# A change to a kernel

A Trainium2 kernel in Tile for eight cores. Each change is traced through the code before it is run; then its result is given, and at the end why.

## The inputs

From the reference program:

~~~python
D_MODEL = 1024
BATCH = 1
SEQ = 512
DEPTH = 2
CHUNK = 64
MIX_WIDTH = D_MODEL
SSM_WIDTH = MIX_WIDTH // 2
SSM_GROUP_CH = 16
SSM_GROUPS = SSM_WIDTH // SSM_GROUP_CH
SSM_STATE = 64
DT_MIN = 1e-3
DT_MAX = 1e-1
ATTN_WIDTH = MIX_WIDTH - SSM_WIDTH
HEAD_DIM = 64
N_HEADS = ATTN_WIDTH // HEAD_DIM
Q_BLOCK = 128
IN_WIDTH = SSM_WIDTH + 3 * ATTN_WIDTH + N_HEADS
PEER_HEADS = 8
PEER_N_KEYS = 128
PEER_EXPERTS = PEER_N_KEYS * PEER_N_KEYS
PEER_TOPK = 16
PEER_QUERY_DIM = 128
PEER_HALF = PEER_QUERY_DIM // 2
PEER_BLOCK = 128
RMS_EPS = 1e-6
kernel_name = "hybrid_s5_fox_peer_trunk"
~~~

The reference program's inputs, by name, type and shape, before any split over the cores:

~~~text
x: bfloat16 [1, 512, 1024]
norm1_g: bfloat16 [2, 1024]
w_in: bfloat16 [2, 1024, 2056]
ssm_lambda_re: bfloat16 [2, 32, 64]
ssm_lambda_im: bfloat16 [2, 32, 64]
ssm_log_dt: bfloat16 [2, 32]
ssm_b_re: bfloat16 [2, 32, 64, 16]
ssm_b_im: bfloat16 [2, 32, 64, 16]
ssm_c_re: bfloat16 [2, 32, 16, 64]
ssm_c_im: bfloat16 [2, 32, 16, 64]
ssm_d: bfloat16 [2, 32, 16]
ssm_w_glu: bfloat16 [2, 512, 512]
ssm_b_glu: bfloat16 [2, 512]
fox_b_f: bfloat16 [2, 8]
g_ssm_out: bfloat16 [2, 512]
g_attn_out: bfloat16 [2, 512]
w_o: bfloat16 [2, 1024, 1024]
norm2_g: bfloat16 [2, 1024]
peer_w_q: bfloat16 [2, 1024, 1024]
peer_keys: bfloat16 [2, 8, 2, 128, 64]
peer_u: bfloat16 [2, 16384, 1024]
peer_v: bfloat16 [2, 16384, 1024]
norm_f: bfloat16 [1024]
~~~

## The kernel

This version passes the check below. Parts that the changes do not touch are left out, as marked.

~~~python
import math
import concourse.bass as bass
from concourse import mybir
F32 = mybir.dt.float32
BF = mybir.dt.bfloat16
U32 = mybir.dt.uint32
ALU = mybir.AluOpType
ACTF = mybir.ActivationFunctionType
AX = mybir.AxisListType
RG = [list(range(8))]
EPS = 1e-6
NEG = -1e30
MAGIC = 12582912.0
TWO_PI_LO = 6.2831850
def input_shard_spec():
    m = ("core_a", "core_b", "hbm")
    return {
        "x": (None, m, None),
        "ssm_lambda_re": (None, m, None),
        "ssm_lambda_im": (None, m, None),
        "ssm_log_dt": (None, m),
        "ssm_b_re": (None, m, None, None),
# ... lines 23 to 30 left out
def kernel(tc, ins, outs):
    nc = tc.nc
    V, S, G, T = nc.vector, nc.scalar, nc.gpsimd, nc.tensor
    out = outs[0]
    from contextlib import ExitStack
    with ExitStack() as es:
        const = es.enter_context(tc.sbuf_pool(name="const", bufs=1))
        wts = es.enter_context(tc.sbuf_pool(name="wts", bufs=1))
        ssm = es.enter_context(tc.sbuf_pool(name="ssm", bufs=1))
        big = es.enter_context(tc.sbuf_pool(name="big", bufs=1))
        pmm = es.enter_context(tc.psum_pool(name="pmm", bufs=4))
        ptr = es.enter_context(tc.psum_pool(name="ptr", bufs=2))
        pac = es.enter_context(tc.psum_pool(name="pac", bufs=1))
        def mm_t(name="mm"):
            return pmm.tile([128, 512], F32, tag="mm", name=name)
        def tr_t(dtype, name="tr"):
            return ptr.tile([128, 512 if dtype == F32 else 1024], dtype, tag="tr", name=name)
        def ac_t(name="ac"):
            return pac.tile([128, 1024], F32, tag="ac", name=name)
        def gather(dst, src, pat, kind="rearrange"):
            pairs = list(zip(dst, src, pat))
            with tc.collective(replica_groups=RG, shared_outs=[d[:] for d in dst], sems=1) as cc:
                (sem,) = cc.sems
                tot = 0
                for d, s_, p_ in pairs:
                    tot += cc.remote_dma_broadcast_einops(d[:], s_[:], remote_sem=sem, **{kind: p_})
                cc.wait_inc(sem, tot, acquire=[d[:] for d in dst])
        pid = nc.sync.partition_id()
        identf = const.tile([128, 128], F32, name="identf")
        G.memset(identf[:], 1.0)
        G.affine_select(identf[:], identf[:], pattern=[[-1, 128]], compare_op=ALU.is_equal, fill=0.0, base=0, channel_multiplier=1)
        identb = const.tile([128, 128], BF, name="identb")
        V.tensor_copy(identb[:], identf[:])
        iota_n = const.tile([128, 128], BF, name="iota_n")
        G.iota(iota_n[:], pattern=[[1, 128]], base=0, channel_multiplier=0, allow_small_or_imprecise_dtypes=True)
        cmask = const.tile([128, 128], F32, name="cmask")
        G.memset(cmask[:], 0.0)
        G.affine_select(cmask[:], cmask[:], pattern=[[-1, 128]], compare_op=ALU.is_ge, fill=NEG, base=0, channel_multiplier=1)
        neghalf = const.tile([128, 1], F32, name="neghalf")
        G.memset(neghalf[:], -0.5)
        ones_c = const.tile([128, 1], F32, name="ones_c")
        G.memset(ones_c[:], 1.0)
        ones_b = const.tile([1, 128], BF, name="ones_b")
        G.memset(ones_b[:], 1.0)
        sg = const.tile([128, 1], F32, name="sg")
        G.memset(sg[0:64, :], 1.0)
        G.memset(sg[64:128, :], -1.0)
        selb = const.tile([128, 4, 64], BF, name="selb")
        G.memset(selb[:], 0.0)
        sel1 = const.tile([128, 16], F32, name="sel1")
# ... lines 81 to 83 left out
        wpl = const.tile([128, 4, 240], BF, name="wpl")
# ... lines 85 to 87 left out
        h = big.tile([64, 1024], F32, name="h0", tag="h", bufs=2)
        xb = const.tile([64, 1024], BF, name="xb")
        nc.sync.dma_start(out=xb[:], in_=ins["x"][0, :, :])
        V.tensor_copy(h[:], xb[:])
        grow = const.tile([48, 128], BF, name="grow")
# ... lines 93 to 99 left out
        gains = const.tile([128, 48], F32, name="gains")
        V.tensor_copy(gains[:], gp[:, 0:48])
        fb = const.tile([128, 2], BF, name="fb")
        nc.sync.dma_start(out=fb[64:65, :], in_=ins["fox_b_f"][:].rearrange("l o -> o l"))
        fbf = const.tile([128, 2], F32, name="fbf")
        V.tensor_copy(fbf[64:65, :], fb[64:65, :])
        COS = ssm.tile([128, 8, 64], F32, name="COS")
        SIN = ssm.tile([128, 8, 64], F32, name="SIN")
        SSIN = ssm.tile([128, 8, 64], F32, name="SSIN")
        DEC = ssm.tile([128, 8, 64], F32, name="DEC")
        MT = ssm.tile([128, 8, 128], F32, name="MT")
        Q1 = ssm.tile([128, 8, 8, 16], F32, name="Q1")
        Q2 = ssm.tile([128, 8, 8, 16], F32, name="Q2")
        WT = ssm.tile([128, 8, 128], F32, name="WT")
        WT2 = ssm.tile([128, 8, 128], F32, name="WT2")
        with tc.sbuf_pool(name="pre", bufs=1) as pre:
            lam = pre.tile([8, 2, 128], BF, name="lam")
# ... lines 117 to 119 left out
            dd = pre.tile([8, 16], BF, name="dd")
            nc.sync.dma_start(out=dd[:], in_=ins["ssm_d"][:].rearrange("l g h -> (l g) h"))
            dd8 = pre.tile([8, 8, 16], BF, name="dd8")
            V.tensor_copy(dd8[:], dd[:].unsqueeze(1).to_broadcast([8, 8, 16]))
            ldt = pre.tile([128, 8], BF, name="ldt")
            nc.sync.dma_start(out=ldt[:], in_=ins["ssm_log_dt"][:].rearrange("l g -> (l g)").unsqueeze(0).to_broadcast([128, 8]))
            X1b = pre.tile([128, 8, 16], BF, name="X1b")
            X2b = pre.tile([128, 8, 16], BF, name="X2b")
# ... lines 128 to 130 left out
            CN = pre.tile([64, 2, 2, 2, 64], BF, name="CN")
# ... lines 132 to 140 left out
            lrli = pre.tile([128, 24], F32, name="lrli")
            V.tensor_copy(lrli[:], pp[:, 0:24])
            lr, li, dcol = lrli[:, 0:8], lrli[:, 8:16], lrli[:, 16:24]
            CT1 = pre.tile([128, 8, 16], F32, name="CT1")
            CT2 = pre.tile([128, 8, 16], F32, name="CT2")
# ... lines 146 to 152 left out
            X1 = pre.tile([128, 8, 16], F32, name="X1")
            X2 = pre.tile([128, 8, 16], F32, name="X2")
            V.tensor_copy(X1[:], X1b[:])
            V.tensor_copy(X2[:], X2b[:])
            dt = pre.tile([128, 8], F32, name="dt")
            S.activation(dt[:], ldt[:], ACTF.Exp)
            lrd = pre.tile([128, 8], F32, name="lrd")
            V.tensor_tensor(lrd[:], lr, dt[:], op=ALU.mult)
            tu = pre.tile([128, 8], F32, name="tu")
            V.tensor_tensor(tu[:], li, dt[:], op=ALU.mult)
            V.tensor_scalar(tu[:], tu[:], 1.0 / (2 * math.pi), None, op0=ALU.mult)
            def frac(dst, src, shape):
                t = pre.tile(shape, F32, tag="fr%d" % len(shape), name="fr")
                V.tensor_scalar(t[:], src, MAGIC, MAGIC, op0=ALU.add, op1=ALU.subtract)
                V.tensor_tensor(dst, src, t[:], op=ALU.subtract)
            frac(tu[:], tu[:], [128, 8])
            ix = pre.tile([128, 81], F32, name="ix")
# ... lines 170 to 173 left out
            t8 = pre.tile([128, 8], F32, name="t8")
            V.tensor_scalar(t8[:], tu[:], 8.0, None, op0=ALU.mult)
            frac(t8[:], t8[:], [128, 8])
            ang = pre.tile([128, 2, 8, 81], F32, name="ang")
            def outer(dst, vec, lo, hi):
                n = hi - lo
                V.tensor_tensor(dst, vec.unsqueeze(2).to_broadcast([128, 8, n]), ix[:, lo:hi].unsqueeze(1).to_broadcast([128, 8, n]), op=ALU.mult)
# ... lines 181 to 186 left out
            mag = pre.tile([128, 8, 17], F32, name="mag")
# ... lines 188 to 194 left out
            Pi = pre.tile([128, 8, 17], F32, name="Pi")
            Pr = pre.tile([128, 8, 17], F32, name="Pr")
            V.tensor_tensor(Pi[:], mag[:], ang[:, 0, :, 0:17], op=ALU.mult)
            V.tensor_tensor(Pr[:], mag[:], ang[:, 1, :, 0:17], op=ALU.mult)
            sPi = pre.tile([128, 8, 17], F32, name="sPi")
            V.tensor_scalar(sPi[:], Pi[:], sg[:, 0:1], None, op0=ALU.mult)
            sc = pre.tile([128, 8, 8], F32, name="sc")
# ... lines 202 to 218 left out
            Bb1 = pre.tile([128, 8, 16], F32, name="Bb1")
            Bb2 = pre.tile([128, 8, 16], F32, name="Bb2")
            tb = pre.tile([128, 8, 16], F32, name="tb")
# ... lines 222 to 227 left out
            Vp = pre.tile([128, 8, 15, 16], F32, name="Vp")
            G.memset(Vp[:], 0.0)
            tq = pre.tile([128, 8, 8, 16], F32, name="tq")
            SH = [128, 8, 8, 16]
            def pw(t, lo):
                return t[:, :, lo : lo + 8].unsqueeze(3).to_broadcast(SH)
            def hb(t):
                return t[:].unsqueeze(2).to_broadcast(SH)
            V.tensor_tensor(Vp[:, :, 0:8, :], pw(Pr, 9), hb(Bb1), op=ALU.mult)
# ... lines 237 to 245 left out
            for l in range(2):
# ... lines 247 to 259 left out
                S.copy(w2[:, :, 0, :], pv[:, :, 1, :])
                S.copy(w2[:, :, 1, :], pv[:, :, 0, :])
        work = es.enter_context(tc.sbuf_pool(name="work", bufs=1, reuse_waits="tile"))
        two = es.enter_context(tc.sbuf_pool(name="two", bufs=2, reuse_waits="tile"))
        oh = es.enter_context(tc.sbuf_pool(name="oh", bufs=4, reuse_waits="tile"))
        uv_ = es.enter_context(tc.sbuf_pool(name="uv", bufs=16, reuse_waits="tile"))
        def rstd_of(ssq, n, scale, name):
            t = two.tile([64, 1], F32, tag="rs", bufs=6, name=name)
            V.tensor_scalar(t[:], ssq, scale, EPS, op0=ALU.mult, op1=ALU.add)
            r = two.tile([64, 1], F32, tag="rs", bufs=6, name=name + "r")
            G.tensor_tensor(r[:], t[:], neghalf[0:64, :], op=ALU.pow)
            return r
        def sumsq(src, n):
            junk = work.tile([64, 1024], BF, tag="junk", name="junk")
            a = two.tile([64, 1], F32, tag="ssq", bufs=4, name="ssq")
            S.activation(junk[:, 0:n], src, ACTF.Square, accum_out=a[:])
            return a
        def trans8(src, gcol, hl):
            p = tr_t(F32)
            for k in range(8):
                T.transpose(p[:, 64 * k : 64 * k + 64], src[:, 128 * k : 128 * k + 128], identf[0:64, 0:64])
            t = work.tile([128, 8, 64], F32, tag="trt", name="trt")
            V.tensor_tensor(t[:], p[:].rearrange("p (k t) -> p k t", k=8), gains[:, gcol : gcol + 8].unsqueeze(2).to_broadcast([128, 8, 64]), op=ALU.mult)
            S.copy(hl[:, 0], t[:])
            V.tensor_tensor(hl[:, 1], t[:], hl[:, 0], op=ALU.subtract)
        for l in range(2):
            wi = wts.tile([128, 8, 4, 64], BF, tag="wi", name="wi")
            for b_, off in enumerate((1024, 512, 0, 1536)):
                nc.sync.dma_start(out=wi[:, :, b_, :], in_=ins["w_in"][l, :, bass.ds(pid * 64 + off, 64)].rearrange("(k p) c -> p k c", p=128))
            wf = wts.tile([128, 8, 1], BF, tag="wf", name="wf")
            nc.sync.dma_start(out=wf[:], in_=ins["w_in"][l, :, bass.ds(pid + 2048, 1)].rearrange("(k p) c -> p k c", p=128))
            wkf = wts.tile([128, 8, 65], BF, tag="wkf", name="wkf")
            V.tensor_copy(wkf[:, :, 0:64], wi[:, :, 0, :])
            V.tensor_copy(wkf[:, :, 64:65], wf[:])
            wglu = wts.tile([128, 4, 512], BF, tag="wglu", name="wglu")
            nc.sync.dma_start(out=wglu[:], in_=ins["ssm_w_glu"][l].rearrange("(k p) c -> p k c", p=128))
            bglu = wts.tile([1, 512], BF, tag="bglu", name="bglu")
            nc.sync.dma_start(out=bglu[:], in_=ins["ssm_b_glu"][l].unsqueeze(0))
            wo = big.tile([128, 8, 1024], BF, tag="wo", name="wo")
            nc.sync.dma_start(out=wo[:], in_=ins["w_o"][l].rearrange("(k p) c -> p k c", p=128))
            kn = wts.tile([128, 8, 2, 64], BF, tag="kn", name="kn")
            nc.sync.dma_start(out=kn[:], in_=ins["peer_keys"][l].rearrange("h a n d -> n h a d"))
            kbd = wts.tile([128, 8, 2, 128], BF, tag="kbd", name="kbd")
            G.memset(kbd[:], 0.0)
            pk = tr_t(BF)
            for hh in range(8):
                T.transpose(pk[:, 128 * hh : 128 * hh + 128], kn[:, hh].rearrange("n a d -> n (a d)"), identb[:])
            pkv = pk[:].rearrange("p (h n) -> p h n", h=8)
            V.tensor_copy(kbd[0:64, :, 0, :], pkv[0:64])
            V.tensor_copy(kbd[64:128, :, 1, :], pkv[64:128])
            UT, VT = [], []
            for e in range(16):
                ur = two.tile([128, 1024], BF, tag="ur", name="ur")
                nc.sync.dma_start(out=ur[:], in_=ins["peer_u"][l, 128 * e : 128 * e + 128, :])
                pu = tr_t(BF)
                for k in range(8):
                    T.transpose(pu[:, 128 * k : 128 * k + 128], ur[:, 128 * k : 128 * k + 128], identb[:])
                ut = uv_.tile([128, 8, 128], BF, tag="uv", name="ut")
                nc.any.tensor_copy(ut[:].rearrange("p k c -> p (k c)"), pu[:])
                UT.append(ut)
            r = rstd_of(sumsq(h[:], 1024)[:], 1024, 1.0 / 1024, "r1")
            xn = work.tile([64, 1024], F32, tag="xn", name="xn")
            V.tensor_scalar(xn[:], h[:], r[:, 0:1], None, op0=ALU.mult)
            xhl = two.tile([128, 2, 8, 64], BF, tag="hl", bufs=2, name="xhl")
            trans8(xn, 8 * l, xhl)
            xall = big.tile([128, 8, 2, 8, 64], BF, tag="xall", name="xall")
            gather([xall], [xhl], ["R p a k t -> S p R a k t"], "repeat")
            def xm(a, k):
                return xall[:, :, a, k, :]
            pkf = mm_t("pkf")
            pqu = mm_t("pqu")
            for k in range(8):
                for a in range(2):
                    st, sp_ = (k == 0 and a == 0), (k == 7 and a == 1)
                    T.matmul(pqu[:], lhsT=wi[:, k, 1:3, :].rearrange("p b c -> p (b c)"), rhs=xm(a, k), start=st, stop=sp_)
            for k in range(8):
                for a in range(2):
                    st, sp_ = (k == 0 and a == 0), (k == 7 and a == 1)
                    T.matmul(pkf[0:65, :], lhsT=wkf[:, k, :], rhs=xm(a, k), start=st, stop=sp_)
            pvt = mm_t("pvt")
            for k in range(8):
                for a in range(2):
                    st, sp_ = (k == 0 and a == 0), (k == 7 and a == 1)
                    T.matmul(pvt[0:64, :], lhsT=wi[:, k, 3, :], rhs=xm(a, k), start=st, stop=sp_)
            vtf = work.tile([64, 512], F32, tag="c2_", name="vtf")
# ... lines 345 to 348 left out
            wq = big.tile([128, 8, 1024], BF, tag="xall", name="wq")
            nc.sync.dma_start(out=wq[:], in_=ins["peer_w_q"][l].rearrange("(k p) c -> p k c", p=128))
            qaug = work.tile([65, 512], F32, tag="a2", name="qaug")
            kaug = work.tile([65, 512], F32, tag="b2", name="kaug")
            S.copy(qaug[0:64, :], pqu[0:64, :])
            G.memset(qaug[64:65, :], 1.0)
            S.copy(kaug[0:64, :], pkf[0:64, :])
            fw = work.tile([128, 2, 512], F32, tag="fw", name="fw")
            f0, f1 = [fw[64:65, q_, :] for q_ in range(2)]
            V.tensor_scalar(f0, pkf[64:65, :], fbf[64:65, l : l + 1], None, op0=ALU.add)
            S.activation(f1, f0, ACTF.Abs)
            S.activation(f1, f1, ACTF.Exp, scale=-1.0)
# ... lines 361 to 363 left out
            V.tensor_tensor_scan(f1, ones_c[64:65, 0:1].to_broadcast([1, 512]), f0, 0.0, op0=ALU.mult, op1=ALU.add)
            V.tensor_scalar(kaug[64:65, :], f1, -8.0, None, op0=ALU.mult)
            vaug = work.tile([128, 4, 129], BF, tag="vaug", name="vaug")
            pvv = pv[:, 0:256].rearrange("p (j c) -> p j c", j=4)
# ... lines 368 to 370 left out
            PT = work.tile([128, 4, 512], BF, tag="PT", name="PT")
            for j in range(4):
# ... lines 373 to 376 left out
                mx = two.tile([128, 1], F32, tag="mx", name="mx")
                V.tensor_reduce(mx[:], ps[:, 0:n], axis=AX.X, op=ALU.max)
                nb = two.tile([128, 1], F32, tag="nb", name="nb")
                V.tensor_scalar(nb[:], mx[:], -0.125, None, op0=ALU.mult)
                P = two.tile([128, 512], BF, tag="P", name="P")
# ... lines 382 to 394 left out
            rz = two.tile([64, 8, 1], F32, tag="rz", name="rz")
            V.reciprocal(rz[:], pov[:, :, 64:65])
            att = work.tile([64, 8, 64], F32, tag="b2", name="att")
            V.tensor_tensor(att[:], pov[:, :, 0:64], rz[:].to_broadcast([64, 8, 64]), op=ALU.mult)
            uhl = work.tile([128, 512], BF, tag="uhl", name="uhl")
            utf = work.tile([64, 512], F32, tag="d2", name="utf")
            S.copy(utf[:], pqu[64:128, :])
            V.tensor_copy(uhl[0:64, :], utf[:])
            ulo = work.tile([64, 512], BF, tag="ulo", name="ulo")
            V.tensor_tensor(ulo[:], utf[:], uhl[0:64, :], op=ALU.subtract)
            V.tensor_copy(uhl[64:128, :], ulo[:])
            pu_ = mm_t("puc")
            uv = uhl[:].rearrange("p (c s) -> p s c", s=8)
# ... lines 408 to 410 left out
            Uc = work.tile([128, 4, 64], F32, tag="Uc", name="Uc")
            S.copy(Uc[:].rearrange("p g c -> p (g c)"), pu_[:, 0:256])
# ... lines 413 to 420 left out
            Z = work.tile([128, 256], F32, tag="Z", name="Z")
            Z2 = work.tile([128, 256], F32, tag="Z2", name="Z2")
            V.tensor_tensor(Z[:], px[:, 0:256], cl, op=ALU.mult)
            V.tensor_tensor(Z2[:], px[:, 256:512], ssl, op=ALU.mult)
            V.tensor_tensor(Z[:], Z[:], Z2[:], op=ALU.add)
            V.tensor_tensor_scan(Z2[:], DEC[:, 4 * l : 4 * l + 4, :].rearrange("p g c -> p (g c)"), Z[:], 0.0, op0=ALU.mult, op1=ALU.add)
            ZC = work.tile([128, 4, 65], F32, tag="ZC", name="ZC")
            ZS = work.tile([128, 4, 65], F32, tag="ZS", name="ZS")
            G.memset(ZC[:, :, 0:1], 0.0)
            G.memset(ZS[:, :, 0:1], 0.0)
            z2v = Z2[:].rearrange("p (g c) -> p g c", g=4)
# ... lines 432 to 440 left out
            ysb = work.tile([64, 8, 64], F32, tag="d2", name="ysb")
            S.activation(ysb[:].rearrange("p s (g h) -> p g s h", g=4), py[0:64, :].rearrange("p (g s h) -> p g s h", g=4, s=8), ACTF.Gelu_apprx_tanh)
            ain = work.tile([64, 8, 64], F32, tag="ain", name="ain")
            sin_ = work.tile([64, 8, 64], F32, tag="sin", name="sin")
# ... lines 445 to 450 left out
            ghl = work.tile([128, 2, 256], BF, tag="ghl", name="ghl")
# ... lines 452 to 458 left out
            th = work.tile([64, 512], F32, tag="a2", name="th")
            S.activation(th[:], pz[0:64, :], ACTF.Tanh, scale=0.5)
            mixed = work.tile([64, 1024], F32, tag="xn", name="mixed")
            ys = work.tile([64, 512], F32, tag="c2_", name="ys")
# ... lines 463 to 467 left out
            mhl = two.tile([128, 2, 8, 64], BF, tag="hl", bufs=2, name="mhl")
            trans8(mixed, 32 + 8 * l, mhl)
            pw2 = ac_t("pwo")
            for hf in range(2):
                for k in range(8):
                    for a in range(2):
                        T.matmul(pw2[0:64, 512 * hf : 512 * hf + 512], lhsT=mhl[:, a, k, :], rhs=wo[:, k, 512 * hf : 512 * hf + 512], start=(k == 0 and a == 0), stop=(k == 7 and a == 1))
            h1 = big.tile([64, 1024], F32, tag="h", bufs=2, name="h1")
            V.tensor_tensor(h1[:], h[:], pw2[0:64, :], op=ALU.add)
            r2 = rstd_of(sumsq(h1[:], 1024)[:], 1024, 1.0 / 1024, "r2")
            hn = work.tile([64, 1024], F32, tag="xn", name="hn")
            V.tensor_scalar(hn[:], h1[:], r2[:, 0:1], None, op0=ALU.mult)
            hhl = two.tile([128, 2, 8, 64], BF, tag="hl", bufs=2, name="hhl")
            trans8(hn, 16 + 8 * l, hhl)
            hh_ = two.tile([128, 8, 64], BF, tag="hh", bufs=1, name="hh")
            V.tensor_copy(hh_[:], hhl[:, 0])
            hall = big.tile([128, 8, 8, 64], BF, tag="hall", name="hall")
            gather([hall], [hh_], ["R p k t -> S p R k t"], "repeat")
            qhl = work.tile([128, 2, 8, 64], BF, tag="c2_", name="qhl")
            pq = mm_t("pq")
            for hh in range(8):
                for k in range(8):
                    for a in range(2):
                        T.matmul(pq[:, 64 * hh : 64 * hh + 64], lhsT=wq[:, k, 128 * hh : 128 * hh + 128], rhs=hhl[:, a, k, :], start=(k == 0 and a == 0), stop=(k == 7 and a == 1))
# ... lines 492 to 498 left out
            sc_ = work.tile([128, 8, 128], F32, tag="PT", name="sc")
            S.copy(sc_[:].rearrange("p r n -> p (r n)"), psc[:])
            top = work.tile([128, 8, 16], F32, tag="top", name="top")
            tix = work.tile([128, 8, 16], U32, tag="tix", name="tix")
            for q_ in range(8):
                s2 = two.tile([128, 128], F32, tag="s2", name="s2")
# ... lines 505 to 509 left out
            tixf = work.tile([128, 8, 16], BF, tag="tixf", name="tixf")
            V.tensor_copy(tixf[:], tix[:])
            cand = work.tile([128, 4, 16, 16], F32, tag="fw", name="cand")
            tv = top[:].rearrange("p (h a) i -> p h a i", a=2)
            V.tensor_tensor(cand[:], tv[:, :, 0, :].unsqueeze(3).to_broadcast([128, 4, 16, 16]), tv[:, :, 1, :].unsqueeze(2).to_broadcast([128, 4, 16, 16]), op=ALU.add)
            best = work.tile([128, 4, 16], F32, tag="best", name="best")
            pos = work.tile([128, 4, 16], U32, tag="pos", name="pos")
            for q_ in range(4):
                cq = cand[:, q_].rearrange("p i j -> p (i j)")
                c2 = two.tile([128, 256], F32, tag="c2", name="c2")
# ... lines 520 to 524 left out
            D = work.tile([128, 3, 4, 16], BF, tag="D", name="D")
            ex = work.tile([128, 4, 16], F32, tag="ex", name="ex")
            V.tensor_tensor(ex[:], best[:], best[:, :, 0:1].to_broadcast([128, 4, 16]), op=ALU.subtract)
            S.activation(ex[:], ex[:], ACTF.Exp)
            es_ = work.tile([128, 4, 1], F32, tag="es", name="es")
# ... lines 530 to 532 left out
            pij = work.tile([128, 2, 4, 16], U32, tag="pij", name="pij")
            V.tensor_scalar(pij[:, 0], pos[:], 4, None, op0=ALU.logical_shift_right)
            V.tensor_scalar(pij[:, 1], pos[:], 15, None, op0=ALU.bitwise_and)
            pijf = work.tile([128, 2, 4, 16], BF, tag="pijf", name="pijf")
            V.tensor_copy(pijf[:], pij[:])
            txv = tixf[:].rearrange("p (h a) i -> p h a i", a=2)
            eq = work.tile([128, 4, 16, 16], BF, tag="d2", name="eq")
# ... lines 540 to 546 left out
            pd = tr_t(BF)
            for q_ in range(3):
                for hg in range(2):
                    T.transpose(pd[64 * hg : 64 * hg + 64, 64 * q_ : 64 * q_ + 64], D[64 * hg : 64 * hg + 64, q_].rearrange("p a b -> p (a b)"), identb[64 * hg : 64 * hg + 64, 64 * hg : 64 * hg + 64])
            DT = work.tile([128, 3, 64], F32, tag="DT", name="DT")
            V.tensor_copy(DT[:].rearrange("p a b -> p (a b)"), pd[:, 0:192])
            act = big.tile([128, 16, 512], BF, tag="xall", name="act")
            for e in range(16):
# ... lines 555 to 558 left out
            for e in range(16):
                vt = uv_.tile([128, 1024], BF, tag="uv", name="vt")
                nc.sync.dma_start(out=vt[:], in_=ins["peer_v"][l, 128 * e : 128 * e + 128, :])
                VT.append(vt)
            pr_ = []
            gbuf = big.tile([128, 4, 8, 16, 16], BF, tag="wo", name="gbuf")
            for j in range(4):
                gs = gbuf[:, j % 2]
                for b4 in range(4):
                    pgt = mm_t("pgt")
                    for t4 in range(4):
                        t_ = 16 * j + 4 * b4 + t4
                        A = oh.tile([128, 128], BF, tag="A", name="A")
                        B = oh.tile([128, 128], BF, tag="B", name="B")
                        V.tensor_scalar(A[:], iota_n[:], DT[:, 0, t_ : t_ + 1], None, op0=ALU.is_equal)
# ... lines 574 to 576 left out
                    nc.any.tensor_copy(dst, pgt[:].rearrange("p (t n) -> p t n", t=4))
                gr = gbuf[:, 2 + j % 2]
                gather([gr], [gs], ["R p S n i -> S p R n i"])
                cf = two.tile([128, 16, 8, 16], BF, tag="cf", bufs=1, name="cf")
# ... lines 581 to 583 left out
                po1 = mm_t("po1")
                po2 = mm_t("po2")
                for e in range(16):
                    for hf, pp_ in ((0, po1), (1, po2)):
                        T.matmul(pp_[:], lhsT=cf[:, e].rearrange("p R i -> p (R i)"), rhs=VT[e][:, 512 * hf : 512 * hf + 512], start=(e == 0), stop=(e == 15))
                part = two.tile([128, 1024], BF, tag="part", name="part")
                S.copy(part[:, 0:512], po1[:])
                V.tensor_copy(part[:, 512:1024], po2[:])
                pr = two.tile([128, 1024], BF, tag="pr", bufs=4, name="pr")
                gather([pr], [part], ["R (S i) d -> S (R i) d"])
                pr_.append(pr)
            psum_ = ac_t("psum")
            for hf in range(2):
                for j in range(4):
                    T.matmul(psum_[0:64, 512 * hf : 512 * hf + 512], lhsT=selb[:, j, :], rhs=pr_[j][:, 512 * hf : 512 * hf + 512], start=(j == 0), stop=(j == 3))
            h2 = big.tile([64, 1024], F32, tag="h", bufs=2, name="h2")
# ... lines 600 to 602 left out
        nfb = work.tile([64, 1024], BF, tag="a2", name="nfb")
        nc.sync.dma_start(out=nfb[:], in_=ins["norm_f"][:].unsqueeze(0).to_broadcast([64, 1024]))
        fo = work.tile([64, 1024], BF, tag="c2_", name="fo")
        V.scalar_tensor_tensor(fo[:], h[:], r[:, 0:1], nfb[:], op0=ALU.mult, op1=ALU.mult)
        fall = big.tile([64, 8, 1024], BF, tag="xall", name="fall")
# ... lines 608 to 610 left out
~~~

## The check

Each version is built for the chip and then run in the instruction-level simulator with its race detector on. The run must end, and the outputs must be finite and agree with the reference within bounds. A version can fail by a data race, a semaphore race, a deadlock, NaN or inf, wrong values, a read of memory that it has not written, or a refusal by the build. The simulator fills memory that was never written with NaN and refuses most reads of bytes that still belong to an earlier tile. Tile gives a tile its slot at its first write; tiles of one tag take their slots in the order in which the code first writes them, while other ready work may be reordered; a deadlock over slots is found when the kernel is built.

## Change 1, to the kernel above

~~~diff
--- before.py
+++ after.py
@@ -39,12 +39,14 @@
         ssm = es.enter_context(tc.sbuf_pool(name="ssm", bufs=1))
         big = es.enter_context(tc.sbuf_pool(name="big", bufs=1))
         pmm = es.enter_context(tc.psum_pool(name="pmm", bufs=4))
-        ptr = es.enter_context(tc.psum_pool(name="ptr", bufs=2))
+        ptr = es.enter_context(tc.psum_pool(name="ptr", bufs=1))
         pac = es.enter_context(tc.psum_pool(name="pac", bufs=1))
         def mm_t(name="mm"):
             return pmm.tile([128, 512], F32, tag="mm", name=name)
         def tr_t(dtype, name="tr"):
             return ptr.tile([128, 512 if dtype == F32 else 1024], dtype, tag="tr", name=name)
+        def ut_t():
+            return ptr.tile([128, 1024], BF, tag="utr", name="utr")
         def ac_t(name="ac"):
             return pac.tile([128, 1024], F32, tag="ac", name=name)
         def gather(dst, src, pat, kind="rearrange"):
@@ -112,7 +114,10 @@
         Q2 = ssm.tile([128, 8, 8, 16], F32, name="Q2")
         WT = ssm.tile([128, 8, 128], F32, name="WT")
         WT2 = ssm.tile([128, 8, 128], F32, name="WT2")
-        with tc.sbuf_pool(name="pre", bufs=1) as pre:
+        work = es.enter_context(tc.sbuf_pool(name="work", bufs=1, reuse_waits="tile"))
+        two = es.enter_context(tc.sbuf_pool(name="two", bufs=2, reuse_waits="tile"))
+        uv_ = es.enter_context(tc.sbuf_pool(name="uv", bufs=16, reuse_waits="tile"))
+        def ssm_prep(pre):
             lam = pre.tile([8, 2, 128], BF, name="lam")
             for c_, nm in enumerate(("ssm_lambda_re", "ssm_lambda_im")):
                 for hf in range(2):
@@ -227,7 +232,7 @@
             V.tensor_tensor(Bb2[:], Bb2[:], tb[:], op=ALU.add)
             Vp = pre.tile([128, 8, 15, 16], F32, name="Vp")
             G.memset(Vp[:], 0.0)
-            tq = pre.tile([128, 8, 8, 16], F32, name="tq")
+            tq = work.tile([128, 8, 8, 16], F32, tag="PT", name="tq")
             SH = [128, 8, 8, 16]
             def pw(t, lo):
                 return t[:, :, lo : lo + 8].unsqueeze(3).to_broadcast(SH)
@@ -243,7 +248,7 @@
             V.tensor_tensor(tq[:], pw(Pi, 1), hb(CT1), op=ALU.mult)
             V.tensor_tensor(Q2[:], Q2[:], tq[:], op=ALU.add)
             V.tensor_scalar(Q2[:], Q2[:], -1.0, None, op0=ALU.mult)
-            for l in range(2):
+            def mt_build(l):
                 pm = mm_t("pmT")
                 pw_ = mm_t("pwT")
                 for g in range(4):
@@ -259,10 +264,7 @@
                 w2 = WT2[:, 4 * l : 4 * l + 4, :].rearrange("p g (a q) -> p g a q", a=2)
                 S.copy(w2[:, :, 0, :], pv[:, :, 1, :])
                 S.copy(w2[:, :, 1, :], pv[:, :, 0, :])
-        work = es.enter_context(tc.sbuf_pool(name="work", bufs=1, reuse_waits="tile"))
-        two = es.enter_context(tc.sbuf_pool(name="two", bufs=2, reuse_waits="tile"))
-        oh = es.enter_context(tc.sbuf_pool(name="oh", bufs=4, reuse_waits="tile"))
-        uv_ = es.enter_context(tc.sbuf_pool(name="uv", bufs=16, reuse_waits="tile"))
+            return mt_build
         def rstd_of(ssq, n, scale, name):
             t = two.tile([64, 1], F32, tag="rs", bufs=6, name=name)
             V.tensor_scalar(t[:], ssq, scale, EPS, op0=ALU.mult, op1=ALU.add)
@@ -274,14 +276,19 @@
             a = two.tile([64, 1], F32, tag="ssq", bufs=4, name="ssq")
             S.activation(junk[:, 0:n], src, ACTF.Square, accum_out=a[:])
             return a
-        def trans8(src, gcol, hl):
+        def trans8(src, gcol, hi, lo):
             p = tr_t(F32)
             for k in range(8):
                 T.transpose(p[:, 64 * k : 64 * k + 64], src[:, 128 * k : 128 * k + 128], identf[0:64, 0:64])
+            pv3 = p[:].rearrange("p (k t) -> p k t", k=8)
+            gb = gains[:, gcol : gcol + 8].unsqueeze(2).to_broadcast([128, 8, 64])
+            if lo is None:
+                V.tensor_tensor(hi, pv3, gb, op=ALU.mult)
+                return
             t = work.tile([128, 8, 64], F32, tag="trt", name="trt")
-            V.tensor_tensor(t[:], p[:].rearrange("p (k t) -> p k t", k=8), gains[:, gcol : gcol + 8].unsqueeze(2).to_broadcast([128, 8, 64]), op=ALU.mult)
-            S.copy(hl[:, 0], t[:])
-            V.tensor_tensor(hl[:, 1], t[:], hl[:, 0], op=ALU.subtract)
+            V.tensor_tensor(t[:], pv3, gb, op=ALU.mult)
+            S.copy(hi, t[:])
+            V.tensor_tensor(lo, t[:], hi, op=ALU.subtract)
         for l in range(2):
             wi = wts.tile([128, 8, 4, 64], BF, tag="wi", name="wi")
             for b_, off in enumerate((1024, 512, 0, 1536)):
@@ -291,6 +298,20 @@
             wkf = wts.tile([128, 8, 65], BF, tag="wkf", name="wkf")
             V.tensor_copy(wkf[:, :, 0:64], wi[:, :, 0, :])
             V.tensor_copy(wkf[:, :, 64:65], wf[:])
+            A_ = 2 if l == 0 else 1
+            r = rstd_of(sumsq(h[:], 1024)[:], 1024, 1.0 / 1024, "r1")
+            xn = work.tile([64, 1024], F32, tag="xn", name="xn")
+            V.tensor_scalar(xn[:], h[:], r[:, 0:1], None, op0=ALU.mult)
+            xhl = two.tile([128, 8, A_, 64], BF, tag="hl", name="xhl")
+            trans8(xn, 8 * l, xhl[:, :, 0, :], xhl[:, :, 1, :] if l == 0 else None)
+            xall = big.tile([128, 8, 8, A_, 64], BF, tag="xall", name="xall")
+            gather([xall], [xhl], ["R p k a t -> S p R k a t"], "repeat")
+            if l == 0:
+                with tc.sbuf_pool(name="pre", bufs=1) as pre:
+                    mtb = ssm_prep(pre)
+                    mtb(0)
+                    mtb(1)
+                late = es.enter_context(tc.sbuf_pool(name="late", bufs=2, reuse_waits="tile"))
             wglu = wts.tile([128, 4, 512], BF, tag="wglu", name="wglu")
             nc.sync.dma_start(out=wglu[:], in_=ins["ssm_w_glu"][l].rearrange("(k p) c -> p k c", p=128))
             bglu = wts.tile([1, 512], BF, tag="bglu", name="bglu")
@@ -299,63 +320,32 @@
             nc.sync.dma_start(out=wo[:], in_=ins["w_o"][l].rearrange("(k p) c -> p k c", p=128))
             kn = wts.tile([128, 8, 2, 64], BF, tag="kn", name="kn")
             nc.sync.dma_start(out=kn[:], in_=ins["peer_keys"][l].rearrange("h a n d -> n h a d"))
-            kbd = wts.tile([128, 8, 2, 128], BF, tag="kbd", name="kbd")
-            G.memset(kbd[:], 0.0)
-            pk = tr_t(BF)
-            for hh in range(8):
-                T.transpose(pk[:, 128 * hh : 128 * hh + 128], kn[:, hh].rearrange("n a d -> n (a d)"), identb[:])
-            pkv = pk[:].rearrange("p (h n) -> p h n", h=8)
-            V.tensor_copy(kbd[0:64, :, 0, :], pkv[0:64])
-            V.tensor_copy(kbd[64:128, :, 1, :], pkv[64:128])
-            UT, VT = [], []
-            for e in range(16):
-                ur = two.tile([128, 1024], BF, tag="ur", name="ur")
-                nc.sync.dma_start(out=ur[:], in_=ins["peer_u"][l, 128 * e : 128 * e + 128, :])
-                pu = tr_t(BF)
-                for k in range(8):
-                    T.transpose(pu[:, 128 * k : 128 * k + 128], ur[:, 128 * k : 128 * k + 128], identb[:])
-                ut = uv_.tile([128, 8, 128], BF, tag="uv", name="ut")
-                nc.any.tensor_copy(ut[:].rearrange("p k c -> p (k c)"), pu[:])
-                UT.append(ut)
-            r = rstd_of(sumsq(h[:], 1024)[:], 1024, 1.0 / 1024, "r1")
-            xn = work.tile([64, 1024], F32, tag="xn", name="xn")
-            V.tensor_scalar(xn[:], h[:], r[:, 0:1], None, op0=ALU.mult)
-            xhl = two.tile([128, 2, 8, 64], BF, tag="hl", bufs=2, name="xhl")
-            trans8(xn, 8 * l, xhl)
-            xall = big.tile([128, 8, 2, 8, 64], BF, tag="xall", name="xall")
-            gather([xall], [xhl], ["R p a k t -> S p R a k t"], "repeat")
             def xm(a, k):
-                return xall[:, :, a, k, :]
+                return xall[:, :, k, a, :]
             pkf = mm_t("pkf")
             pqu = mm_t("pqu")
-            for k in range(8):
-                for a in range(2):
-                    st, sp_ = (k == 0 and a == 0), (k == 7 and a == 1)
-                    T.matmul(pqu[:], lhsT=wi[:, k, 1:3, :].rearrange("p b c -> p (b c)"), rhs=xm(a, k), start=st, stop=sp_)
-            for k in range(8):
-                for a in range(2):
-                    st, sp_ = (k == 0 and a == 0), (k == 7 and a == 1)
-                    T.matmul(pkf[0:65, :], lhsT=wkf[:, k, :], rhs=xm(a, k), start=st, stop=sp_)
             pvt = mm_t("pvt")
-            for k in range(8):
-                for a in range(2):
-                    st, sp_ = (k == 0 and a == 0), (k == 7 and a == 1)
-                    T.matmul(pvt[0:64, :], lhsT=wi[:, k, 3, :], rhs=xm(a, k), start=st, stop=sp_)
+            for dst, w_ in (
+                (pkf[0:65, :], lambda k: wkf[:, k, :]),
+                (pqu[:], lambda k: wi[:, k, 1:3, :].rearrange("p b c -> p (b c)")),
+                (pvt[0:64, :], lambda k: wi[:, k, 3, :]),
+            ):
+                for k in range(8):
+                    for a in range(A_):
+                        T.matmul(dst, lhsT=w_(k), rhs=xm(a, k), start=(k == 0 and a == 0), stop=(k == 7 and a == A_ - 1))
             vtf = work.tile([64, 512], F32, tag="c2_", name="vtf")
             S.copy(vtf[:], pvt[0:64, :])
             pv = tr_t(F32)
             for j in range(4):
                 T.transpose(pv[:, 64 * j : 64 * j + 64], vtf[:, 128 * j : 128 * j + 128], identf[0:64, 0:64])
             wq = big.tile([128, 8, 1024], BF, tag="xall", name="wq")
-            nc.sync.dma_start(out=wq[:], in_=ins["peer_w_q"][l].rearrange("(k p) c -> p k c", p=128))
+            nc.gpsimd.dma_start(out=wq[:], in_=ins["peer_w_q"][l].rearrange("(k p) c -> p k c", p=128))
             qaug = work.tile([65, 512], F32, tag="a2", name="qaug")
             kaug = work.tile([65, 512], F32, tag="b2", name="kaug")
-            S.copy(qaug[0:64, :], pqu[0:64, :])
-            G.memset(qaug[64:65, :], 1.0)
-            S.copy(kaug[0:64, :], pkf[0:64, :])
             fw = work.tile([128, 2, 512], F32, tag="fw", name="fw")
             f0, f1 = [fw[64:65, q_, :] for q_ in range(2)]
             V.tensor_scalar(f0, pkf[64:65, :], fbf[64:65, l : l + 1], None, op0=ALU.add)
+            S.preload_act_table_set("natural_log_exp_and_others")
             S.activation(f1, f0, ACTF.Abs)
             S.activation(f1, f1, ACTF.Exp, scale=-1.0)
             S.activation(f1, f1, ACTF.Ln, bias=1.0)
@@ -363,7 +353,11 @@
             V.tensor_tensor(f0, f0, f1, op=ALU.subtract)
             V.tensor_tensor_scan(f1, ones_c[64:65, 0:1].to_broadcast([1, 512]), f0, 0.0, op0=ALU.mult, op1=ALU.add)
             V.tensor_scalar(kaug[64:65, :], f1, -8.0, None, op0=ALU.mult)
-            vaug = work.tile([128, 4, 129], BF, tag="vaug", name="vaug")
+            S.copy(kaug[0:64, :], pkf[0:64, :])
+            S.copy(qaug[0:64, :], pqu[0:64, :])
+            G.memset(qaug[64:65, :], 1.0)
+            mix = big.tile([128, 2048], F32, tag="hall", name="mix")
+            vaug = mix[:, 0:260].bitcast(BF)[:, 0:516].rearrange("p (j c) -> p j c", j=4)
             pvv = pv[:, 0:256].rearrange("p (j c) -> p j c", j=4)
             V.tensor_copy(vaug[:, :, 0:64], pvv)
             G.memset(vaug[:, :, 64:65], 1.0)
@@ -396,20 +390,20 @@
             V.reciprocal(rz[:], pov[:, :, 64:65])
             att = work.tile([64, 8, 64], F32, tag="b2", name="att")
             V.tensor_tensor(att[:], pov[:, :, 0:64], rz[:].to_broadcast([64, 8, 64]), op=ALU.mult)
-            uhl = work.tile([128, 512], BF, tag="uhl", name="uhl")
+            uhl = mix[:, 260:516].bitcast(BF)
             utf = work.tile([64, 512], F32, tag="d2", name="utf")
             S.copy(utf[:], pqu[64:128, :])
             V.tensor_copy(uhl[0:64, :], utf[:])
-            ulo = work.tile([64, 512], BF, tag="ulo", name="ulo")
-            V.tensor_tensor(ulo[:], utf[:], uhl[0:64, :], op=ALU.subtract)
-            V.tensor_copy(uhl[64:128, :], ulo[:])
+            ulo = mix[0:64, 516:772].bitcast(BF)
+            V.tensor_tensor(ulo, utf[:], uhl[0:64, :], op=ALU.subtract)
+            V.tensor_copy(uhl[64:128, :], ulo)
             pu_ = mm_t("puc")
-            uv = uhl[:].rearrange("p (c s) -> p s c", s=8)
+            uv = uhl.rearrange("p (c s) -> p s c", s=8)
             for g in range(4):
                 for s in range(8):
                     T.matmul(pu_[:, 64 * g : 64 * g + 64], lhsT=wpl[:, g, 112 - 16 * s : 240 - 16 * s], rhs=uv[:, s, :], start=(s == 0), stop=(s == 7))
-            Uc = work.tile([128, 4, 64], F32, tag="Uc", name="Uc")
-            S.copy(Uc[:].rearrange("p g c -> p (g c)"), pu_[:, 0:256])
+            Uc = mix[:, 772:1028].rearrange("p (g c) -> p g c", g=4)
+            S.copy(Uc.rearrange("p g c -> p (g c)"), pu_[:, 0:256])
             px = mm_t("px")
             for g in range(4):
                 n = 4 * l + g
@@ -418,17 +412,16 @@
             cl = COS[:, 4 * l : 4 * l + 4, :].rearrange("p g c -> p (g c)")
             sl = SIN[:, 4 * l : 4 * l + 4, :].rearrange("p g c -> p (g c)")
             ssl = SSIN[:, 4 * l : 4 * l + 4, :].rearrange("p g c -> p (g c)")
-            Z = work.tile([128, 256], F32, tag="Z", name="Z")
-            Z2 = work.tile([128, 256], F32, tag="Z2", name="Z2")
-            V.tensor_tensor(Z[:], px[:, 0:256], cl, op=ALU.mult)
-            V.tensor_tensor(Z2[:], px[:, 256:512], ssl, op=ALU.mult)
-            V.tensor_tensor(Z[:], Z[:], Z2[:], op=ALU.add)
-            V.tensor_tensor_scan(Z2[:], DEC[:, 4 * l : 4 * l + 4, :].rearrange("p g c -> p (g c)"), Z[:], 0.0, op0=ALU.mult, op1=ALU.add)
+            Z, Z2 = mix[:, 1028:1284], mix[:, 1284:1540]
+            V.tensor_tensor(Z, px[:, 0:256], cl, op=ALU.mult)
+            V.tensor_tensor(Z2, px[:, 256:512], ssl, op=ALU.mult)
+            V.tensor_tensor(Z, Z, Z2, op=ALU.add)
+            V.tensor_tensor_scan(Z2, DEC[:, 4 * l : 4 * l + 4, :].rearrange("p g c -> p (g c)"), Z, 0.0, op0=ALU.mult, op1=ALU.add)
             ZC = work.tile([128, 4, 65], F32, tag="ZC", name="ZC")
-            ZS = work.tile([128, 4, 65], F32, tag="ZS", name="ZS")
+            ZS = mix[:, 1540:1800].rearrange("p (g c) -> p g c", g=4)
             G.memset(ZC[:, :, 0:1], 0.0)
             G.memset(ZS[:, :, 0:1], 0.0)
-            z2v = Z2[:].rearrange("p (g c) -> p g c", g=4)
+            z2v = Z2.rearrange("p (g c) -> p g c", g=4)
             V.tensor_tensor(ZC[:, :, 1:65], z2v, COS[:, 4 * l : 4 * l + 4, :], op=ALU.mult)
             V.tensor_tensor(ZS[:, :, 1:65], z2v, SIN[:, 4 * l : 4 * l + 4, :], op=ALU.mult)
             py = mm_t("py")
@@ -440,6 +433,24 @@
                 T.matmul(o_, lhsT=ZS[:, g, 0:64], rhs=Q2[:, n].rearrange("p s h -> p (s h)"), start=False, stop=True)
             ysb = work.tile([64, 8, 64], F32, tag="d2", name="ysb")
             S.activation(ysb[:].rearrange("p s (g h) -> p g s h", g=4), py[0:64, :].rearrange("p (g s h) -> p g s h", g=4, s=8), ACTF.Gelu_apprx_tanh)
+            kbd = wts.tile([128, 8, 2, 128], BF, tag="kbd", name="kbd")
+            G.memset(kbd[:], 0.0)
+            pk = ut_t()
+            for hh in range(8):
+                T.transpose(pk[:, 128 * hh : 128 * hh + 128], kn[:, hh].rearrange("n a d -> n (a d)"), identb[:])
+            pkv = pk[:].rearrange("p (h n) -> p h n", h=8)
+            V.tensor_copy(kbd[0:64, :, 0, :], pkv[0:64])
+            V.tensor_copy(kbd[64:128, :, 1, :], pkv[64:128])
+            UT, VT = [], []
+            for e in range(16):
+                ur = two.tile([128, 1024], BF, tag="ur", name="ur")
+                nc.sync.dma_start(out=ur[:], in_=ins["peer_u"][l, 128 * e : 128 * e + 128, :])
+                pu = ut_t()
+                for k in range(8):
+                    T.transpose(pu[:, 128 * k : 128 * k + 128], ur[:, 128 * k : 128 * k + 128], identb[:])
+                ut = uv_.tile([128, 8, 128], BF, tag="uv", name="ut")
+                nc.any.tensor_copy(ut[:].rearrange("p k c -> p (k c)"), pu[:])
+                UT.append(ut)
             ain = work.tile([64, 8, 64], F32, tag="ain", name="ain")
             sin_ = work.tile([64, 8, 64], F32, tag="sin", name="sin")
             gather([sin_, ain], [ysb, att], ["R (S q) s f -> S (q s) R f", "R t S f -> S t R f"])
@@ -465,22 +476,25 @@
             rs = rstd_of(sumsq(ys[:], 512)[:], 512, 0.25 / 512, "rsm")
             V.tensor_scalar(mixed[:, 0:512], ys[:], rs[:, 0:1], 0.5, op0=ALU.mult, op1=ALU.mult)
             V.tensor_scalar(mixed[:, 512:1024], av, ra[:, 0:1], None, op0=ALU.mult)
-            mhl = two.tile([128, 2, 8, 64], BF, tag="hl", bufs=2, name="mhl")
-            trans8(mixed, 32 + 8 * l, mhl)
+            mhl = two.tile([128, 8, 2, 64], BF, tag="hl", name="mhl")
+            trans8(mixed, 32 + 8 * l, mhl[:, :, 0, :], mhl[:, :, 1, :])
             pw2 = ac_t("pwo")
+            h1 = big.tile([64, 1024], F32, tag="h", bufs=2, name="h1")
+            sq2 = []
             for hf in range(2):
+                c_ = slice(512 * hf, 512 * hf + 512)
                 for k in range(8):
-                    for a in range(2):
-                        T.matmul(pw2[0:64, 512 * hf : 512 * hf + 512], lhsT=mhl[:, a, k, :], rhs=wo[:, k, 512 * hf : 512 * hf + 512], start=(k == 0 and a == 0), stop=(k == 7 and a == 1))
-            h1 = big.tile([64, 1024], F32, tag="h", bufs=2, name="h1")
-            V.tensor_tensor(h1[:], h[:], pw2[0:64, :], op=ALU.add)
-            r2 = rstd_of(sumsq(h1[:], 1024)[:], 1024, 1.0 / 1024, "r2")
+                    T.matmul(pw2[:, c_], lhsT=mhl[:, k].rearrange("p a t -> p (a t)"), rhs=wo[:, k, c_], start=(k == 0), stop=(k == 7))
+                V.tensor_tensor(h1[:, c_], h[:, c_], pw2[0:64, c_], op=ALU.add)
+                V.tensor_tensor(h1[:, c_], h1[:, c_], pw2[64:128, c_], op=ALU.add)
+                sq2.append(sumsq(h1[:, c_], 512))
+            V.tensor_tensor(sq2[0][:], sq2[0][:], sq2[1][:], op=ALU.add)
+            r2 = rstd_of(sq2[0][:], 1024, 1.0 / 1024, "r2")
             hn = work.tile([64, 1024], F32, tag="xn", name="hn")
             V.tensor_scalar(hn[:], h1[:], r2[:, 0:1], None, op0=ALU.mult)
-            hhl = two.tile([128, 2, 8, 64], BF, tag="hl", bufs=2, name="hhl")
-            trans8(hn, 16 + 8 * l, hhl)
             hh_ = two.tile([128, 8, 64], BF, tag="hh", bufs=1, name="hh")
-            V.tensor_copy(hh_[:], hhl[:, 0])
+            hlo = two.tile([128, 8, 64], BF, tag="hlo", bufs=1, name="hlo")
+            trans8(hn, 16 + 8 * l, hh_[:], hlo[:])
             hall = big.tile([128, 8, 8, 64], BF, tag="hall", name="hall")
             gather([hall], [hh_], ["R p k t -> S p R k t"], "repeat")
             qhl = work.tile([128, 2, 8, 64], BF, tag="c2_", name="qhl")
@@ -488,7 +502,7 @@
             for hh in range(8):
                 for k in range(8):
                     for a in range(2):
-                        T.matmul(pq[:, 64 * hh : 64 * hh + 64], lhsT=wq[:, k, 128 * hh : 128 * hh + 128], rhs=hhl[:, a, k, :], start=(k == 0 and a == 0), stop=(k == 7 and a == 1))
+                        T.matmul(pq[:, 64 * hh : 64 * hh + 64], lhsT=wq[:, k, 128 * hh : 128 * hh + 128], rhs=(hh_, hlo)[a][:, k, :], start=(k == 0 and a == 0), stop=(k == 7 and a == 1))
             S.copy(qhl[:, 0].rearrange("p h t -> p (h t)"), pq[:])
             V.tensor_tensor(qhl[:, 1].rearrange("p h t -> p (h t)"), pq[:], qhl[:, 0].rearrange("p h t -> p (h t)"), op=ALU.subtract)
             psc = ac_t("psc")
@@ -544,58 +558,80 @@
                 V.tensor_tensor(eq[:], eq[:], txv[:, :, a, :].unsqueeze(2).to_broadcast(SH4), op=ALU.mult)
                 with nc.allow_low_precision("one-hot sums of small integers are exact"):
                     V.tensor_reduce(D[:, a], eq[:], axis=AX.X, op=ALU.add)
-            pd = tr_t(BF)
-            for q_ in range(3):
-                for hg in range(2):
-                    T.transpose(pd[64 * hg : 64 * hg + 64, 64 * q_ : 64 * q_ + 64], D[64 * hg : 64 * hg + 64, q_].rearrange("p a b -> p (a b)"), identb[64 * hg : 64 * hg + 64, 64 * hg : 64 * hg + 64])
+            act = big.tile([128, 16, 512], BF, tag="xall", name="act")
+            gbuf = big.tile([128, 4, 8, 16, 16], BF, tag="wo", name="gbuf")
+            for e in range(16):
+                vt = uv_.tile([128, 1024], BF, tag="uv", name="vt")
+                nc.sync.dma_start(out=vt[:], in_=ins["peer_v"][l, 128 * e : 128 * e + 128, :])
+                VT.append(vt)
             DT = work.tile([128, 3, 64], F32, tag="DT", name="DT")
-            V.tensor_copy(DT[:].rearrange("p a b -> p (a b)"), pd[:, 0:192])
-            act = big.tile([128, 16, 512], BF, tag="xall", name="act")
-            for e in range(16):
+            pr_, cfs = {}, {}
+            def u_stage(e):
                 pa = mm_t("pa")
                 for k in range(8):
                     T.matmul(pa[:], lhsT=UT[e][:, k, :], rhs=hall[:, :, k, :], start=(k == 0), stop=(k == 7))
                 S.activation(act[:, e, :], pa[:], ACTF.Gelu_apprx_tanh)
-            for e in range(16):
-                vt = uv_.tile([128, 1024], BF, tag="uv", name="vt")
-                nc.sync.dma_start(out=vt[:], in_=ins["peer_v"][l, 128 * e : 128 * e + 128, :])
-                VT.append(vt)
-            pr_ = []
-            gbuf = big.tile([128, 4, 8, 16, 16], BF, tag="wo", name="gbuf")
-            for j in range(4):
-                gs = gbuf[:, j % 2]
+            def d_stage():
+                pd = tr_t(BF)
+                for q_ in range(3):
+                    for hg in range(2):
+                        T.transpose(pd[64 * hg : 64 * hg + 64, 64 * q_ : 64 * q_ + 64], D[64 * hg : 64 * hg + 64, q_].rearrange("p a b -> p (a b)"), identb[64 * hg : 64 * hg + 64, 64 * hg : 64 * hg + 64])
+                V.tensor_copy(DT[:].rearrange("p a b -> p (a b)"), pd[:, 0:192])
+            def g_stage(j):
+                gs, gr = gbuf[:, j % 2], gbuf[:, 2 + j % 2]
                 for b4 in range(4):
                     pgt = mm_t("pgt")
                     for t4 in range(4):
                         t_ = 16 * j + 4 * b4 + t4
-                        A = oh.tile([128, 128], BF, tag="A", name="A")
-                        B = oh.tile([128, 128], BF, tag="B", name="B")
-                        V.tensor_scalar(A[:], iota_n[:], DT[:, 0, t_ : t_ + 1], None, op0=ALU.is_equal)
+                        A = late.tile([128, 128], BF, tag="A", bufs=16, name="A")
+                        B = late.tile([128, 128], BF, tag="B", bufs=16, name="B")
+                        G.tensor_scalar(A[:], iota_n[:], DT[:, 0, t_ : t_ + 1], None, op0=ALU.is_equal)
                         V.tensor_scalar(B[:], iota_n[:], DT[:, 1, t_ : t_ + 1], DT[:, 2, t_ : t_ + 1], op0=ALU.is_equal, op1=ALU.mult)
                         T.matmul(pgt[:, 128 * t4 : 128 * t4 + 128], lhsT=B[:], rhs=A[:], start=True, stop=True)
                     dst = gs.rearrange("p S n i -> p i (S n)")[:, 4 * b4 : 4 * b4 + 4, :]
-                    nc.any.tensor_copy(dst, pgt[:].rearrange("p (t n) -> p t n", t=4))
-                gr = gbuf[:, 2 + j % 2]
+                    S.copy(dst, pgt[:].rearrange("p (t n) -> p t n", t=4))
                 gather([gr], [gs], ["R p S n i -> S p R n i"])
-                cf = two.tile([128, 16, 8, 16], BF, tag="cf", bufs=1, name="cf")
+                cf = late.tile([128, 16, 8, 16], BF, tag="cf", bufs=1, name="cf")
                 av_ = act[:].rearrange("p n (R j i) -> p R n j i", R=8, j=4)
                 for R_ in range(8):
                     V.tensor_tensor(cf[:, :, R_, :], av_[:, R_, :, j, :], gr[:, R_], op=ALU.mult)
+                cfs[j] = cf
+            def v_stage(j):
                 po1 = mm_t("po1")
                 po2 = mm_t("po2")
                 for e in range(16):
                     for hf, pp_ in ((0, po1), (1, po2)):
-                        T.matmul(pp_[:], lhsT=cf[:, e].rearrange("p R i -> p (R i)"), rhs=VT[e][:, 512 * hf : 512 * hf + 512], start=(e == 0), stop=(e == 15))
-                part = two.tile([128, 1024], BF, tag="part", name="part")
+                        T.matmul(pp_[:], lhsT=cfs[j][:, e].rearrange("p R i -> p (R i)"), rhs=VT[e][:, 512 * hf : 512 * hf + 512], start=(e == 0), stop=(e == 15))
+                part = late.tile([128, 1024], BF, tag="part", name="part")
                 S.copy(part[:, 0:512], po1[:])
                 V.tensor_copy(part[:, 512:1024], po2[:])
-                pr = two.tile([128, 1024], BF, tag="pr", bufs=4, name="pr")
+                pr = late.tile([128, 1024], BF, tag="pr", bufs=4, name="pr")
                 gather([pr], [part], ["R (S i) d -> S (R i) d"])
-                pr_.append(pr)
+                pr_[j] = pr
             psum_ = ac_t("psum")
-            for hf in range(2):
-                for j in range(4):
+            def r_stage(j):
+                for hf in range(2):
                     T.matmul(psum_[0:64, 512 * hf : 512 * hf + 512], lhsT=selb[:, j, :], rhs=pr_[j][:, 512 * hf : 512 * hf + 512], start=(j == 0), stop=(j == 3))
+            with tc.manual_schedule(engines={mybir.EngineType.PE}):
+                for e in range(12):
+                    u_stage(e)
+                d_stage()
+                u_stage(12)
+                u_stage(13)
+                g_stage(0)
+                u_stage(14)
+                g_stage(1)
+                u_stage(15)
+                v_stage(0)
+                g_stage(2)
+                v_stage(1)
+                r_stage(0)
+                g_stage(3)
+                v_stage(2)
+                r_stage(1)
+                v_stage(3)
+                r_stage(2)
+                r_stage(3)
             h2 = big.tile([64, 1024], F32, tag="h", bufs=2, name="h2")
             V.tensor_tensor(h2[:], h1[:], psum_[0:64, :], op=ALU.add)
             h = h2
~~~

### Trace

1. Hunks in order.
 - PSUM: `ptr` goes to bufs=1 and gains tag `utr`.
 - `work`, `two` and `uv_` open before `pre`; the preparation becomes `ssm_prep(pre)`; `tq` moves to `work` tag `PT`.
 - `mt_build(l)` is returned; pool `oh` is dropped.
 - `trans8` takes `hi, lo`; `xhl` and `xall` are re-laid with `A_`, and their gather moves forward; `late` opens after `pre` closes.
 - The K/Q/V matmuls become one loop; `wq` loads from the GpSimd queue; a table preload is added; the `kaug`/`qaug` copies move.
 - `mix` (tag `hall`) holds `vaug`, `uhl`, `ulo`, `Uc`, `Z`, `Z2`, `ZS`.
 - `kbd`, `kn` and `UT` work moves behind `ysb`.
 - `pw2` uses 128 output rows; `h1` is formed in halves; `hh_` and `hlo` replace `hhl`.
 - The expert part becomes `u_stage`, `d_stage`, `g_stage`, `v_stage`, `r_stage` under a manual TensorE order; the A tiles move to GpSimd; `pr_` and `cfs` are dicts.

2. PSUM. `pmm` takes 4 banks, tags `tr` and `utr` take 1 each (512 fp32 or 1024 bf16 is 2 KiB), and `pac` takes 2 (1024 fp32). That is 8 of 8, so it fits.

3. SBUF, visible tiles only, bytes per partition.
 - `const` 6944, `wts` 16448, `ssm` 28672, `big` 49152 (8192 for `h`, then 16384, 16384, 8192), `uv` 32768, `work` about 34752, `two` about 15872. Sum 184608.
 - `late`: A 16×256, B 16×256, `cf` 4096, `part` 2×2048, `pr` 4×2048, together 24576. Total 209184.
 - The Trainium skill gives about 208 KiB usable, 212992 bytes. Visible `pre` tiles are about 21.9 KB plus a fraction scratch of up to 5184, near 211.6 KB. Some `pre` lines are left out, so the fit is close and not fully provable; no overflow is shown.

4. Pool `mix`. Is any pair of views overlapping? Float columns: `vaug` 0–260 (520 bf16, 516 used = 4×129), `uhl` 260–516 (512 bf16), `ulo` 516–772, `Uc` 772–1028, `Z` 1028–1284, `Z2` 1284–1540, `ZS` 1540–1800 (4×65). All are disjoint and inside 2048. `hall` takes the slot only after the `mix` accessors are done. `ZS` column 0 has its memset and columns 1:65 their product. Disjoint and written.

5. Front end. For l=0, `xhl` is `[128, 8, 2, 64]`, and both parts are written by `trans8`; for l=1, `A_`=1 and only `hi` is written, with `stop=(k == 7 and a == A_ - 1)` closing at k=7, a=0. `xall` matches "S p R k a t", and `xm` reads `[:, :, k, a, :]`. Names and shapes agree. `wq` takes slot `xall` after the last of the three matmul groups; none of those needs a later GpSimd instruction.

6. `pw2[:, c_]`: lhsT has 2×64 = 128 columns, so rows 0–63 carry the hi part and 64–127 the lo part. `h1` adds `pw2[0:64, c_]`, then `pw2[64:128, c_]`. Each add has one SBUF and one PSUM input, within the one-PSUM-input rule of the Trainium skill's PSUM page; the quadrant hang needs two SBUF inputs in different quadrants, and here there is one. The two halves lie in different banks, so reading half 0 while half 1 is accumulated touches no common bank. Legal.

7. GpSimd `G.tensor_scalar(A[:], iota_n[:], DT[:, 0, t_ : t_ + 1], ...)`: all operands are in SBUF (`DT` is copied from `pd` by VectorE). No PSUM operand.

8. Tag `uv`. The 16 `vt` loads are now written before `u_stage`. Does `vt` 0 waiting for `UT[0]` deadlock? Its slot frees once `u_stage(0)` has run, which needs `hall`, `UT[0]` and an `mm` bank, none of them behind `vt`. `v_stage(0)` stands after `u_stage(15)`, so all 16 slots can free before `VT` is first needed. No cycle appears.

9. `psum_`: `r_stage(0)` starts both banks, j=1,2 accumulate, j=3 stops; the two `hf` groups are in separate banks. Sound.

10. Now the order of the stages against `act`. Writer: `S.activation(act[:, e, :], pa[:], ACTF.Gelu_apprx_tanh)`, one e per `u_stage`. The printed order is `for e in range(12): u_stage(e)`, `d_stage()`, `u_stage(12)`, `u_stage(13)`, `g_stage(0)`, `u_stage(14)`, `g_stage(1)`, `u_stage(15)`, `v_stage(0)`.

 What does `g_stage(0)` read? After its one-hot matmuls and the gather it builds `av_ = act[:].rearrange("p n (R j i) -> p R n j i", R=8, j=4)` and runs `V.tensor_tensor(cf[:, :, R_, :], av_[:, R_, :, j, :], gr[:, R_], op=ALU.mult)` for R_ = 0..7. The `n` axis is unsliced, so each trip reads n = 0..15.

 - R_=0, j=0: columns 0–15 of all 16 rows of `act`.
 - R_=4, j=0: columns 256–271, again all 16 rows.
 - R_=7, j=0: columns 448–463, again all 16.

 When these reads are recorded, `act[:, 0..13, :]` have writers; `act[:, 14, :]` and `act[:, 15, :]` have none.

11. Could the schedule move the reads behind the missing writers? Dependencies are taken from access history in the order the code issues accesses. A read of row 14 recorded before its first write gives no read-after-write edge; the later `u_stage(14)` write instead must wait for that read. So the multiply for j=0 runs before the activations of e=14 and e=15 land in `act`, on every legal schedule. The manual order covers only `EngineType.PE`, and even there `u_stage(14)` follows `g_stage(0)`; nothing names VectorE.

 For j=1, `g_stage(1)` stands before `u_stage(15)`, so it also reads row 15 unwritten. `g_stage(2)` and `g_stage(3)` come after and are sound.

12. What is in those bytes? `act` is 16×512×2 = 16384 bytes in slot `xall`, taken by the first write, that of `u_stage(0)`. Before it the slot held `wq`, fully loaded with `peer_w_q`. Rows 14 and 15 (bytes 14336–16383) therefore still hold `wq`'s k=7 block. They are finite, but belong to an earlier tile, and the simulator refuses that read. It is met in layer 0, before any output is compared.

13. Does `cf` with bufs=1 lock up first? `cf` 1 is written before `v_stage(0)` is traced, so its write waits for `v_stage(0)` to release `cf` 0. `v_stage(0)` needs `cf` 0, `VT` and two `mm` banks. `u_stage(14)`'s copy into `act` waits for the `cf` 0 reads, which wait for gather 0 and not for e=14 (no edge exists). The banks drain through ScalarE. No cycle shows up.

14. Weighing. The stale read of `act` rows 14 and 15 in `g_stage(0)` is certain on every schedule and comes ahead of any wrong output value. The SBUF total is tight but not shown to overflow. The expected result is a refused read of bytes of an earlier tile.

Verdict before the run: it reads memory that it has not written, or goes out of bounds (chance of passing: 4 in 100).

### Result

The version read memory that it had not written, or went out of bounds.

~~~text
concourse.bass_interp.WorkerFailure: Worker process crashed during simulation: 2 (exit code 1), 7 (exit code 1)
Worker 2 raised RuntimeError: Attempt to read data for sbuf tensor act_1305 (id: 190) accessed memory that's potentially conflicting with
- wq_519 (line 341, id: 80)
(The other workers' errors are in this exception's `raised`, and on stderr.)
~~~

## Trying a fix

Steps 10 to 12 found this fault. `act_1305` is `act`, `wq_519` the earlier tile of slot `xall`, and line 341 and id 80 belong to `wq`, id 190 to `act`. The repair puts the multiply into `v_stage`, behind `u_stage(15)`, and keeps the printed TensorE order.

~~~diff
--- before.py
+++ after.py
@@ -592,4 +592,6 @@
                     S.copy(dst, pgt[:].rearrange("p (t n) -> p t n", t=4))
                 gather([gr], [gs], ["R p S n i -> S p R n i"])
+            def v_stage(j):
+                gr = gbuf[:, 2 + j % 2]
                 cf = late.tile([128, 16, 8, 16], BF, tag="cf", bufs=1, name="cf")
                 av_ = act[:].rearrange("p n (R j i) -> p R n j i", R=8, j=4)
@@ -597,5 +599,4 @@
                     V.tensor_tensor(cf[:, :, R_, :], av_[:, R_, :, j, :], gr[:, R_], op=ALU.mult)
                 cfs[j] = cf
-            def v_stage(j):
                 po1 = mm_t("po1")
                 po2 = mm_t("po2")
~~~

All four multiplies now follow the sixteen activations, so every row of `act` has its writer first. `v_stage(0)` reads its `gr` before `g_stage(2)` refills it, and `v_stage(1)` before `g_stage(3)`. `cf` with bufs=1 is now filled and used once per stage, and no space is added. Left are faults that the crash hid: values with one bf16 part in layer 1, or a race in the moved gathers. Passing is likely. Chance of passing: 82 in 100.

The patched version passed the check.

The pass confirms that no row of `act` is read ahead of its activation; the patched version was not run on a chip. The patch cures the fault and keeps the TensorE order. It gives up multiplies issued inside `g_stage(j)`: those of j=2 now follow `g_stage(3)` in the code, beyond what the fault needed. "All four multiplies" miscounts: each of the four stages has eight, over `R_`.

## Why change 1 failed

Dependencies follow the order in which the code issues accesses, so a consumer placed ahead of a producer makes that producer's write wait for the read. In the kernel before the change, a complete loop of 16 activations stood ahead of the `j` loop, so every multiply had its writers.

By the code, a chip would be harmed too: the products of rows 14 and 15 for j=0, and of row 15 for j=1, would use stale `wq` weights instead of activations. Not run there.

The trace in hindsight. Steps 10 to 12 decided it and hold. Step 1 lists `kn` among the work that moves behind `ysb`; its tile and its load stay where they were, and only the transposes that read it move. Step 4 calls `mix` a pool; it is one tile of pool `big`, with tag `hall`.

In step 3 the printed tiles that remain in `pre` sum to 21780 bytes, the fraction scratch left out, `ang` being 5184 and `Vp` 7680, which is close to the trace's figure. `late` opens after `pre` closes.

Step 13 holds: the slot of `cf` 0 is released only when all its accessors are done, and `v_stage(0)` is one of them. It left out that the activation of `u_stage(15)` waits for the `cf` 1 multiplies, whose reads of row 15 come before it in program order. That activation keeps one `mm` bank of four, which leaves `v_stage(0)` its two.

The failing run reached the simulator, so the build had already settled space and a slot deadlock; the patched version passed both as well.

To carry over. When a loop is split into interleaved stages, compare each consumer's whole read extent with the producer calls placed before it in program order, since a reader issued first gets no edge from the later writer.
